# A change to a kernel

A Trainium2 kernel in Tile for eight cores. Each change is traced through the code before it is run; then its result is given, and at the end why.

## The inputs

From the reference program:

~~~python
D_MODEL = 1024
BATCH = 1
SEQ = 512
DEPTH = 2
GRID_W = 64
N_FOURIER_GROUPS = 4
FOURIER_GROUP_DIM = 128
D_FOURIER = N_FOURIER_GROUPS * FOURIER_GROUP_DIM
N_Q_HEADS = 8
N_KV_HEADS = 2
HEAD_DIM = 64
D_ATTN = N_Q_HEADS * HEAD_DIM
D_KV = N_KV_HEADS * HEAD_DIM
ROPE_AXIS_DIM = HEAD_DIM // 2
ROPE_THETA = 10000.0
Q_BLOCK = 128
D_GATE = D_MODEL
SPLITS = [D_FOURIER,
          D_FOURIER + D_ATTN,
          D_FOURIER + D_ATTN + D_KV,
          D_FOURIER + D_ATTN + 2 * D_KV,
          D_FOURIER + D_ATTN + 2 * D_KV + D_GATE]
D_IN_PROJ = D_FOURIER + D_ATTN + 2 * D_KV + 2 * D_GATE
PEER_HEADS = 8
PEER_N_KEYS = 128
PEER_N_EXPERTS = PEER_N_KEYS * PEER_N_KEYS
PEER_TOPK = 16
PEER_QUERY_DIM = 256
PEER_HALF = PEER_QUERY_DIM // 2
PEER_TOKEN_BLOCK = 128
DEEPNORM_ALPHA = (2.0 * DEPTH) ** 0.25
DEEPNORM_BETA = (8.0 * DEPTH) ** -0.25
LN_EPS = 1e-5
RMS_EPS = 1e-6
kernel_name = "hybrid_fnet_gqa_peer_deepnorm_encoder"
_drawn_inputs = setup_float32
def setup_float32(seed: int = 0) -> dict:
    key = jax.random.key(0)
    ks = jax.random.split(key, 20)
    nrm = jax.random.normal
    f32 = jnp.float32
    x = nrm(ks[0], (BATCH, SEQ, D_MODEL), f32)
    ln0_g = 1.0 + 0.02 * nrm(ks[1], (D_MODEL,), f32)
    ln0_b = 0.02 * nrm(ks[2], (D_MODEL,), f32)
    w_in = nrm(ks[3], (DEPTH, D_MODEL, D_IN_PROJ), f32) * D_MODEL ** -0.5
    b_gate = 0.01 * nrm(ks[4], (DEPTH, 2, D_MODEL), f32)
    q_norm_g = 1.0 + 0.02 * nrm(ks[5], (DEPTH, HEAD_DIM), f32)
    k_norm_g = 1.0 + 0.02 * nrm(ks[6], (DEPTH, HEAD_DIM), f32)
    w_branch_fourier = nrm(ks[7], (DEPTH, D_FOURIER, D_MODEL), f32) * D_FOURIER ** -0.5
    w_branch_attn = nrm(ks[8], (DEPTH, D_ATTN, D_MODEL), f32) * D_ATTN ** -0.5
    w_out = nrm(ks[9], (DEPTH, D_MODEL, D_MODEL), f32) * (DEEPNORM_BETA * D_MODEL ** -0.5)
    ln1_g = 1.0 + 0.02 * nrm(ks[10], (DEPTH, D_MODEL), f32)
    ln1_b = 0.02 * nrm(ks[11], (DEPTH, D_MODEL), f32)
    peer_w_query = nrm(ks[12], (DEPTH, D_MODEL, PEER_HEADS * PEER_QUERY_DIM), f32) * D_MODEL ** -0.5
    peer_sub_keys = nrm(ks[13], (DEPTH, PEER_HEADS, 2, PEER_N_KEYS, PEER_HALF), f32) * PEER_HALF ** -0.5
    peer_u = nrm(ks[14], (DEPTH, PEER_N_EXPERTS, D_MODEL), f32) * D_MODEL ** -0.5
    peer_v = nrm(ks[15], (DEPTH, PEER_N_EXPERTS, D_MODEL), f32) * (DEEPNORM_BETA * PEER_HEADS ** -0.5)
    ln2_g = 1.0 + 0.02 * nrm(ks[16], (DEPTH, D_MODEL), f32)
    ln2_b = 0.02 * nrm(ks[17], (DEPTH, D_MODEL), f32)
    return {"x": x, "ln0_g": ln0_g, "ln0_b": ln0_b, "w_in": w_in, "b_gate": b_gate,
            "q_norm_g": q_norm_g, "k_norm_g": k_norm_g,
            "w_branch_fourier": w_branch_fourier, "w_branch_attn": w_branch_attn,
            "w_out": w_out, "ln1_g": ln1_g, "ln1_b": ln1_b,
            "peer_w_query": peer_w_query, "peer_sub_keys": peer_sub_keys,
            "peer_u": peer_u, "peer_v": peer_v, "ln2_g": ln2_g, "ln2_b": ln2_b}
def setup_float32(seed=0):
    import zlib
    import numpy as np
    out = dict(_drawn_inputs(seed))
    spreads = {}
    factors = {'b_gate': 8.0, 'q_norm_g': 8.0, 'k_norm_g': 8.0}
    for name, (base, spread) in spreads.items():
        noise = np.random.default_rng([zlib.crc32(name.encode()), seed]).standard_normal(out[name].shape)
        drawn = base * np.exp(spread * noise) if base else spread * noise
        out[name] = __import__('jax').numpy.asarray(drawn.astype(out[name].dtype))
    for name, factor in factors.items():
        out[name] = (out[name] * factor).astype(out[name].dtype)
    return out
def setup_inputs():
    return {k: jnp.asarray(v).astype(jnp.bfloat16) for k, v in setup_float32(0).items()}
~~~

## The kernel

This version passes the check below. Parts that the changes do not touch are left out, as marked.

~~~python
import numpy as np
import ml_dtypes
from concourse import mybir
import concourse.bass as bass
F32 = mybir.dt.float32
BF = mybir.dt.bfloat16
I32 = mybir.dt.int32
ACT = mybir.ActivationFunctionType
ALU = mybir.AluOpType
AX = mybir.AxisListType
GROUPS = [list(range(8))]
ALPHA = float((2.0 * 2) ** 0.25)
SHARD = ("core_a", "core_b", "hbm")
def input_shard_spec():
    return {
        "x": (None, SHARD, None),
        "peer_u": (None, SHARD, None),
        "peer_v": (None, SHARD, None),
    }
def _tables():
    p = np.arange(128)[:, None, None]
    pos = (4 * np.arange(128)[None, None, :] + np.arange(4)[None, :, None])
# ... lines 23 to 31 left out
    row = np.repeat(np.arange(8, dtype=np.float32), 64)
    col = np.tile(np.arange(64, dtype=np.float32), 8)
# ... lines 34 to 38 left out
    sgn = np.tile(np.concatenate([-np.ones(16), np.ones(16)]), 2)[None]
# ... lines 40 to 42 left out
def kernel(tc, ins, outs):
    nc = tc.nc
    V, A, P, T = nc.vector, nc.scalar, nc.gpsimd, nc.tensor
# ... lines 46 to 51 left out
    LG = "gelu_and_others"
    L6 = "natural_log_exp_and_others"
    import contextlib
    with contextlib.ExitStack() as st:
# ... lines 56 to 63 left out
        ap_ = st.enter_context(tc.sbuf_pool(name="act", bufs=1))
# ... lines 65 to 69 left out
        def PA(name, dt=F32, n=512):
            return acc.tile([128, n], dt, name=name, tag="acc")
        def PG(name, dt=F32, n=512):
            return gps.tile([128, n], dt, name=name, tag="gps")
        def PT(name, dt=BF, n=1024):
            return tpp.tile([128, n], dt, name=name, tag="tp")
        def after(dma, inst):
            tc.add_manual_dep(dma.ins, inst.ins.name, mybir.DependencyInfo(mybir.DependencyClass.Sync, mybir.DependencyReason.DATA), reason="load behind a send")
        st.enter_context(tc.manual_schedule(engines={mybir.EngineType.PE, mybir.EngineType.Activation, mybir.EngineType.DVE, mybir.EngineType.SP}))
        x_sb = vst.tile([64, 1024], BF, name="x_sb", tag="vs")
        nc.sync.dma_start(out=x_sb[:], in_=ins["x"][0])
        ident = cst.tile([128, 128], BF, name="ident")
        A.dma_start(out=ident[:], in_=ident_d[:])
        A.preload_act_table_set(L6)
        prm0_raw = cst.tile([16, 128], BF, name="prm0_raw")
        nc.sync.dma_start(out=prm0_raw[0:8, :], in_=ins["ln0_g"].rearrange("(a p) -> a p", p=128))
        nc.sync.dma_start(out=prm0_raw[8:16, :], in_=ins["ln0_b"].rearrange("(a p) -> a p", p=128))
        prm_raw = cst.tile([64, 128], BF, name="prm_raw")
        for i, n in enumerate(("ln1_g", "ln1_b", "ln2_g", "ln2_b")):
            P.dma_start(out=prm_raw[i * 16:i * 16 + 16, :], in_=ins[n].rearrange("l (a p) -> (l a) p", p=128))
        bg_raw = cst.tile([4, 128], BF, name="bg_raw")
        gqk = cst.tile([128, 2, 2, 64], BF, name="gqk")
# ... lines 92 to 95 left out
        def load_wqk(l, dep=None):
            w = wsrc[l]
            wqk = wp.tile([128, 8, 640], BF, name="wqk")
            d = nc.sync.dma_start(out=wqk[:], in_=w[:, 512:1152].rearrange("(k p) c -> p k c", p=128))
            if dep is not None:
                after(d, dep)
            return wqk
        def load_front(l):
            w = wsrc[l]
            wf = wp.tile([128, 8, 128], BF, name="wf")
            nc.sync.dma_start(out=wf[:], in_=w[:, bass.ds(128 * (pid // 2), 128)].rearrange("(k p) c -> p k c", p=128))
            wv = wp.tile([128, 8, 64], BF, name="wv")
            nc.sync.dma_start(out=wv[:], in_=w[:, bass.ds(1152 + 64 * (pid // 4), 64)].rearrange("(k p) c -> p k c", p=128))
            return wv, wf
        def load_gates(l, dep=None):
            w = wsrc[l]
            wg = oha.tile([128, 8, 2, 128], BF, name="wg", tag="gsd")
            for g in range(2):
                d = nc.sync.dma_start(out=wg[:, :, g, :], in_=w[:, bass.ds(1280 + 1024 * g + 128 * pid, 128)].rearrange("(k p) c -> p k c", p=128))
                if dep is not None:
                    after(d, dep)
            return wg
        def mid_loader(l):
            wbo = big.tile([128, 16, 1024], BF, name="wbo", tag="big")
            wb, wo = wbo[:, 0:8], wbo[:, 8:16]
            def branch_weights(dep=None):
                for d in (nc.sync.dma_start(out=wb[0:64], in_=ins["w_branch_fourier"][l].rearrange("(r p) c -> p r c", p=64)),
                          nc.sync.dma_start(out=wb[64:128], in_=ins["w_branch_attn"][l].rearrange("(r p) c -> p r c", p=64))):
                    if dep is not None:
                        after(d, dep)
            def out_weights(k0, k1, dep=None):
                d = nc.sync.dma_start(out=wo[:, k0:k1], in_=ins["w_out"][l].rearrange("(k p) c -> p k c", p=128)[:, k0:k1])
                if dep is not None:
                    after(d, dep)
            return wb, wo, branch_weights, out_weights
        wqk = load_wqk(0)
        fd_t = cst.tile([128, 128], BF, name="fd_t")
        rope_t = cst.tile([128, 2, 64], F32, name="rope_t")
        for h in range(2):
            nc.sync.dma_start(out=rope_t[h * 64:h * 64 + 64], in_=rope_d[bass.ds(64 * pid, 64), :].rearrange("p (a c) -> p a c", a=2))
        front = load_front(0)
        nc.sync.dma_start(out=fd_t[:], in_=fd_d[:, bass.ds(128 * (pid % 2), 128)])
        for l in range(2):
            nc.sync.dma_start(out=bg_raw[2 * l:2 * l + 2, :], in_=ins["b_gate"][l, :, bass.ds(128 * pid, 128)])
        seq_t = cst.tile([128, 4, 2, 128], BF, name="seq_t")
        nc.sync.dma_start(out=seq_t[:], in_=seq_d[:].rearrange("p (m c q) -> p m c q", m=4, c=2))
        ones = cst.tile([128, 128], BF, name="ones")
        V.memset(ones[:], 1.0 / 1024.0)
        eps_ln = cst.tile([128, 1], F32, name="eps_ln")
        V.memset(eps_ln[:], 1e-5)
        eps_rms = cst.tile([128, 1], F32, name="eps_rms")
        V.memset(eps_rms[:], 1e-6)
        one_t = cst.tile([128, 1], F32, name="one_t")
        V.memset(one_t[:], 1.0)
        itr = cst.tile([128, 128, 8], BF, name="itr")
        P.iota(itr[:], pattern=[[1, 128], [0, 8]], base=0, channel_multiplier=0, allow_small_or_imprecise_dtypes=True)
        iti = cst.tile([128, 128], I32, name="iti")
# ... lines 153 to 155 left out
        prm = cst.tile([128, 80], F32, name="prm")
        V.tensor_copy(prm[:, 0:16], prm0_ps[:, :16])
        nbg = cst.tile([128, 4], F32, name="nbg")
        def bc(col):
            return prm[:, col * 8:col * 8 + 8].unsqueeze(2).to_broadcast([128, 8, 64])
        def load_peer(l, dep=None):
            wq = wp.tile([128, 8, 256], BF, name="wq")
            d1 = nc.sync.dma_start(out=wq[:], in_=ins["peer_w_query"][l][:, bass.ds(256 * pid, 256)].rearrange("(k p) c -> p k c", p=128))
            kraw = wp.tile([128, 2, 128], BF, name="kraw")
            d2 = nc.sync.dma_start(out=kraw[:], in_=ins["peer_sub_keys"][l, bass.ds(pid, 1)].rearrange("h s k j -> k (h s) j"))
            if dep is not None:
                after(d1, dep)
                after(d2, dep)
            return wq, kraw
        def u_loader(l):
            uT = big.tile([128, 16, 8, 128], BF, name="uT", tag="big")
            src = ins["peer_u"][l].rearrange("(j p) d -> p j d", p=128)
            raw = {}
            def load(j2, dep=None):
                raw[j2] = ust.tile([128, 2, 1024], BF, name="ur")
                d = nc.sync.dma_start(out=raw[j2][:], in_=src[:, 2 * j2:2 * j2 + 2, :])
                if dep is not None:
                    after(d, dep)
            def steps(j0, j1, act=False, ahead=True, dep=None):
                for j2 in range(j0, j1):
                    ur = raw.pop(j2)
# ... lines 182 to 194 left out
        def load_v(l, d2, dep=None):
            v = vst.tile([128, 16, 256], BF, name="v", tag="vs")
            d = nc.sync.dma_start(out=v[:], in_=ins["peer_v"][l].rearrange("(j p) d -> p j d", p=128)[:, :, d2 * 256:d2 * 256 + 256])
            if dep is not None:
                after(d, dep)
            return v
        def rope_tables(l):
            E = V if l == 0 else P
            gc = ap_.tile([128, 5, 64], F32, name="gc")
            gs = ap_.tile([128, 5, 64], F32, name="gs")
            for ps_, h0, n, q in ((slice(0, 64), 0, 5, 0), (slice(64, 128), 0, 3, 0), (slice(64, 128), 3, 2, 1)):
                hs = slice(h0, h0 + n)
                E.tensor_tensor(gc[ps_, hs, :], rope_t[ps_, 0].unsqueeze(1).to_broadcast([64, n, 64]),
                                gqk[ps_, l, q, :].unsqueeze(1).to_broadcast([64, n, 64]), op=ALU.mult)
                for a in range(2):
                    for h in range(2):
                        o0 = a * 32 + h * 16
                        s0 = a * 32 + (1 - h) * 16
                        E.tensor_tensor(gs[ps_, hs, o0:o0 + 16], rope_t[ps_, 1, o0:o0 + 16].unsqueeze(1).to_broadcast([64, n, 16]),
                                        gqk[ps_, l, q, s0:s0 + 16].unsqueeze(1).to_broadcast([64, n, 16]), op=ALU.mult)
            return gc, gs
        def residual_ln(xres, o, gcol, split, full=True):
            z = ap_.tile([128, 8, 64], F32, name="z")
            zb = ap_.tile([128, 8, 64], BF, name="zb", tag="zf")
            sq = ap_.tile([128, 8, 64], BF, name="sq", tag="xf")
            mom = PG("mom")
            for dst in (zb, z):
                for hh in range(2):
                    s = slice(hh * 4, hh * 4 + 4)
                    if xres is None:
                        V.tensor_copy(dst[:, s], o[:, s])
                    else:
                        V.scalar_tensor_tensor(dst[:, s], xres[:, s], ALPHA, o[:, s], op0=ALU.mult, op1=ALU.add)
                    if dst is zb:
                        A.activation(sq[:, s], zb[:, s], ACT.Square)
            for dt in range(8):
                T.matmul(mom[:, 0:64], ones[:], zb[:, dt, :], start=(dt == 0), stop=(dt == 7))
            for dt in range(8):
                T.matmul(mom[:, 64:128], ones[:], sq[:, dt, :], start=(dt == 0), stop=(dt == 7))
            musq = ap_.tile([128, 64], F32, name="musq")
            mus = ap_.tile([128, 64], F32, name="mus")
            rs = ap_.tile([128, 64], F32, name="rs")
            zc = ap_.tile([128, 8, 64], F32, name="zc", tag="zc")
            x32 = a2.tile([128, 8, 64], F32, name="x32")
            xhi = a2.tile([128, 8, 64], BF, name="xhi")
            xlo = ap_.tile([128, 8, 64], BF, name="xlo") if split else None
            hs = (slice(0, 4), slice(4, 8))
            def pb(col, s):
                return prm[:, col * 8 + s.start:col * 8 + s.stop].unsqueeze(2).to_broadcast([128, 4, 64])
            V.tensor_copy(mus[:], mom[:, 0:64])
            V.tensor_tensor(musq[:], mus[:], mus[:], op=ALU.mult)
            V.tensor_tensor(rs[:], mom[:, 64:128], musq[:], op=ALU.subtract)
            V.tensor_scalar(rs[:], rs[:], 0.0, None, op0=ALU.max)
            A.activation(rs[:], rs[:], ACT.Ln, bias=eps_ln[:])
            A.activation(rs[:], rs[:], ACT.Exp, scale=-0.5)
            for E, s in ((V, hs[0]), (P, hs[1])):
                E.tensor_tensor(zc[:, s], z[:, s], mus[:].unsqueeze(1).to_broadcast([128, 4, 64]), op=ALU.subtract)
                E.tensor_tensor(zc[:, s], zc[:, s], pb(gcol, s), op=ALU.mult)
            for s in hs:
                V.tensor_tensor(zc[:, s], zc[:, s], rs[:].unsqueeze(1).to_broadcast([128, 4, 64]), op=ALU.mult)
                if split:
                    V.tensor_tensor(x32[:, s], zc[:, s], pb(gcol + (2 if gcol else 1), s), op=ALU.add)
                    A.copy(xhi[:, s], x32[:, s])
                else:
                    V.tensor_tensor(xhi[:, s], zc[:, s], pb(gcol + (2 if gcol else 1), s), op=ALU.add)
            for s in hs:
                if split:
                    V.tensor_tensor(xlo[:, s], x32[:, s], xhi[:, s], op=ALU.subtract)
                elif full:
                    V.tensor_tensor(x32[:, s], zc[:, s], pb(gcol + (2 if gcol else 1), s), op=ALU.add)
            return x32, xhi, xlo
        def allgather_x(xo, stream):
            xa = ap_.tile([128, 8, 8, 64], BF, name="xa")
            with tc.collective(replica_groups=GROUPS, shared_outs=[xa[:]], sems=1, stream=stream) as cc:
                inc = cc.remote_dma_broadcast_einops(xa[:].rearrange("p r k t -> p r (k t)"), xo[:].rearrange("p k t -> p (k t)"),
                                                     remote_sem=cc.sems[0], repeat="R p f -> S p R f")
                cc.wait_inc(cc.sems[0], inc, acquire=[xa[:]])
            return xa, cc.last_trigger
        px = PT("px")
        for dt in range(8):
            T.transpose(px[:, dt * 64:dt * 64 + 64], x_sb[:, dt * 128:dt * 128 + 128], ident[:64, :64])
        x32, xhi, xlo = residual_ln(None, px[:, :512].rearrange("p (a b) -> p a b", a=8), 0, True)
        prm_ps = PT("prm_ps")
        T.transpose(prm_ps[:, :64], prm_raw[:], ident[:64, :64])
        V.tensor_copy(prm[:, 16:80], prm_ps[:, :64])
        V.tensor_scalar(gqk[:, :, 0, :], gqk[:, :, 0, :], 0.125, None, op0=ALU.mult)
        uT, u_steps = u_loader(0)
        for l in range(2):
            wv, wf = front
            xa, t_x = allgather_x(xhi, "x")
            if l == 0:
                gc, gs = rope_tables(0)
            pq = PA("pq")
            for i, xs in enumerate((xhi, xlo)):
                for dt in range(8):
                    for u in range(2):
# ... lines 291 to 293 left out
            sqq = ap_.tile([128, 5, 64], F32, name="sqq", tag="zc")
            A.activation(sqq[:], pq3, ACT.Square)
            ra = oha.tile([128, 5, 64], F32, name="ra", tag="ohA")
            rb = oha.tile([128, 10, 2, 16], F32, name="rb", tag="ohB")
# ... lines 298 to 300 left out
            ss = ap_.tile([128, 5], F32, name="ss")
# ... lines 302 to 307 left out
            rr = oha.tile([128, 5, 64], F32, name="rr", tag="ohB")
            V.tensor_tensor(rr[:], ra[:], ss[:].unsqueeze(2).to_broadcast([128, 5, 64]), op=ALU.mult)
            hl = ap_.tile([128, 5, 2, 64], BF, name="hl")
            A.copy(hl[:, :, 0, :], rr[:])
            V.tensor_tensor(hl[:, :, 1, :], rr[:], hl[:, :, 0, :], op=ALU.subtract)
            vsb = ap_.tile([128, 4, 64], BF, name="vsb")
            pvv = PA("pvv")[:, :256].rearrange("p (a b) -> p a b", a=4)
            for tt in range(4):
                for dt in range(8):
                    for u in range(2):
                        T.matmul(pvv[u * 64:u * 64 + 64, tt, :], xa[:, 2 * tt + u, dt, :], wv[:, dt, :], start=(dt == 0), stop=(dt == 7))
            ycat = ap_.tile([128, 512], BF, name="ycat")
            pxf = PA("pxf")
            for dt in range(8):
                T.matmul(pxf[:], wf[:, dt, :], xa[:, :, dt, :], start=(dt == 0), stop=(dt == 7))
            xf = ap_.tile([128, 512], BF, name="xf")
            A.copy(xf[:], pxf[:])
            A.copy(vsb[:], pvv)
            pqT = PG("pqT", BF, 1024)
            pkT = PG("pkT", BF, 1024)
            for h in range(8):
                b0 = 0 if h < 5 else 64
                T.transpose((pqT if h < 5 else pkT)[:, h * 64:h * 64 + 64], hl[b0:b0 + 64, h % 5].rearrange("p a c -> p (a c)"), ident[b0:b0 + 64, b0:b0 + 64])
            for i in range(4):
                for u in range(2):
                    T.transpose(pkT[u * 64:u * 64 + 64, 512 + i * 64:576 + i * 64], hl[64:128, 3 + i // 2, i % 2], ident[64:128, 64:128])
            sqk = oha.tile([128, 8, 3, 64], BF, name="sqk", tag="gsd")
            A.copy(sqk[:, 0:5, 0, :], pqT[:, 0:320].rearrange("p (s t) -> p s t", s=5))
            A.copy(sqk[:, 5:8, 0, :], pkT[:, 320:512].rearrange("p (s t) -> p s t", s=3))
            for kh in range(2):
                V.tensor_copy(sqk[:, 4 * kh:4 * kh + 4, 1:3, :], pkT[:, 512 + 128 * kh:640 + 128 * kh].rearrange("p (g t) -> p g t", g=2).unsqueeze(1).to_broadcast([128, 4, 2, 64]))
            rqk = grp.tile([128, 3, 8, 64], BF, name="rqk", tag="grt")
            with tc.collective(replica_groups=GROUPS, shared_outs=[rqk[:]], sems=1, stream="q") as cc:
                inc = cc.remote_dma_broadcast_einops(rqk[:], sqk[:], remote_sem=cc.sems[0], rearrange="R p S g t -> S p g R t")
                cc.wait_inc(cc.sems[0], inc, acquire=[rqk[:]])
            t_q = cc.last_trigger
            if l == 0:
                wb, wo, load_wb, load_wo = mid_loader(0)
                wg = load_gates(0, t_q)
                load_wb()
                load_wo(0, 4)
            else:
                wb, wo = mid1[0:2]
            ge = grp.tile([128, 2, 512], F32, name="ge", tag="grt")
            gate = oha.tile([128, 2, 512], BF, name="gate", tag="ohA")
            def gate_mm(g):
                pg = PA("pg")
                for dt in range(8):
                    T.matmul(pg[:], wg[:, dt, g, :], xa[:, :, dt, :], start=(dt == 0), stop=(dt == 7))
                return pg
            def gate_exp(g, pg):
                A.activation(ge[:, g, :], pg[:], ACT.Exp, bias=nbg[:, 2 * l + g:2 * l + g + 1], scale=-1.0)
            def gate_log():
                V.tensor_scalar(ge[:], ge[:], 3.0e38, None, op0=ALU.min)
                A.activation(ge[:], ge[:], ACT.Ln, bias=one_t[:])
                A.activation(gate[:], ge[:], ACT.Exp, scale=-1.0)
            if l == 0:
                bgp = PT("bgp")
                T.transpose(bgp[:, :4], bg_raw[:], ident[:4, :4])
                V.tensor_scalar(nbg[:], bgp[:, :4], -1.0, None, op0=ALU.mult)
            pz = PA("pz")
            for tt in range(4):
                T.matmul(pz[:, tt * 128:tt * 128 + 128], xf[:, tt * 128:tt * 128 + 128], fd_t[:], start=True, stop=True)
            zz = oha.tile([128, 2, 2, 128], F32, name="zz", tag="ohB")
            zp, zm = zz[:, 0], zz[:, 1]
            zs = ap_.tile([128, 4, 128], F32, name="zs", tag="zc")
# ... lines 374 to 376 left out
            ab = ap_.tile([128, 4, 128], BF, name="ab", tag="zf")
# ... lines 378 to 383 left out
            pT = grp.tile([128, 4, 4, 128], BF, name="pT", tag="grt")
            sc = [None] * 4
            prs = [None] * 4
            def score(qt):
                psc = PA("psc")
                for g in range(2):
                    T.matmul(psc[:], rqk[:, 0, 2 * qt:2 * qt + 2, :].rearrange("p a b -> p (a b)"), rqk[:, 1 + g].rearrange("p a b -> p (a b)"), start=(g == 0), stop=(g == 1))
                sc[qt] = psc
            def smax(qt):
                nb = a4.tile([128, 1], F32, name="nb")
                V.tensor_reduce(nb[:], sc[qt][:], axis=AX.X, op=ALU.max, negate=True)
                pr = a4.tile([128, 512], BF, name="pr")
                rsum = a4.tile([128, 1], F32, name="rsum")
                A.activation(pr[:], sc[qt][:], ACT.Exp, bias=nb[:], accum_out=rsum[:])
                prs[qt] = (pr, rsum)
            def norm(qt):
                pr, rsum = prs[qt]
                V.reciprocal(rsum[:], rsum[:])
                V.tensor_scalar(pr[:], pr[:], rsum[:], None, op0=ALU.mult)
                pp = PG("pp", BF, 1024)
                for s4 in range(4):
                    T.transpose(pp[:, s4 * 128:s4 * 128 + 128], pr[:, s4 * 128:s4 * 128 + 128], ident[:])
                return pp
            def unload(qt, pp, act=False):
                (A.copy if act else V.tensor_copy)(pT[:, :, qt, :], pp[:, :512].rearrange("p (a b) -> p a b", a=4))
            if l == 1:
                pg0 = gate_mm(0)
                gate_exp(0, pg0)
            for qt in range(4):
                score(qt)
            if l == 1:
                pg1 = gate_mm(1)
            smax(0)
            smax(1)
            smax(2)
            if l == 0:
                pg0 = gate_mm(0)
            p0 = norm(0)
            smax(3)
            p1 = norm(1)
            unload(0, p0)
            p2 = norm(2)
            unload(1, p1, True)
            if l == 0:
                gate_exp(0, pg0)
            else:
                gate_exp(1, pg1)
            p3 = norm(3)
            unload(2, p2)
            unload(3, p3, True)
            pyf = PA("pyf")
            for m in range(4):
                for h in range(2):
                    T.matmul(pyf[:64, m * 128:m * 128 + 128], ab[:, m, h * 64:h * 64 + 64], seq_t[:, m, h, :], start=(h == 0), stop=(h == 1))
            A.copy(ycat[0:64, :].rearrange("p (q m) -> p m q", m=4), pyf[:64, :].rearrange("p (m q) -> p m q", m=4))
            if l == 1:
                gate_log()
            pya = PA("pya")
            for s4 in range(4):
                T.matmul(pya[64:128, :], vsb[:, s4, :], pT[:, s4].rearrange("p a b -> p (a b)"), start=(s4 == 0), stop=(s4 == 3))
            if l == 0:
                pg1 = gate_mm(1)
            V.tensor_copy(ycat[64:128, :], pya[64:128, :])
            if l == 0:
                gate_exp(1, pg1)
            if l == 0:
                gate_log()
            else:
                u_steps(3, 4, True)
            yr = ap_.tile([128, 8, 64], BF, name="yr", tag="hl")
            with tc.collective(replica_groups=GROUPS, shared_outs=[yr[:]], sems=1, stream="y") as cc:
                inc = cc.remote_dma_broadcast_einops(yr[:], ycat[:].rearrange("p (s t) -> p s t", s=8), remote_sem=cc.sems[0], rearrange="R p S t -> S p R t")
                cc.wait_inc(cc.sems[0], inc, acquire=[yr[:]])
            gr = oha.tile([128, 8, 2, 64], BF, name="gr", tag="ohB")
            with tc.collective(replica_groups=GROUPS, shared_outs=[gr[:]], sems=1, stream="gate") as cc:
                inc = cc.remote_dma_broadcast_einops(gr[:], gate[:], remote_sem=cc.sems[0], rearrange="R p g (S t) -> S p R g t")
                cc.wait_inc(cc.sems[0], inc, acquire=[gr[:]])
            t_g = cc.last_trigger
            if l == 0:
                load_wo(4, 8, t_g)
                wq, kraw = load_peer(0)
                for j in range(3):
                    u_steps.load(j)
            pbf = PA("pbf").__getitem__(slice(None)).rearrange("p (a b) -> p a b", a=8)
            pba = PA("pba").__getitem__(slice(None)).rearrange("p (a b) -> p a b", a=8)
            for dt in range(8):
                for r in range(8):
                    T.matmul(pbf[:, dt, :], wb[0:64, r, dt * 128:dt * 128 + 128], yr[0:64, r, :], start=(r == 0), stop=(r == 7))
                    T.matmul(pba[:, dt, :], wb[64:128, r, dt * 128:dt * 128 + 128], yr[64:128, r, :], start=(r == 0), stop=(r == 7))
            if l == 1:
                u_steps(4, 5, True)
            m1 = ap_.tile([128, 8, 64], BF, name="m1", tag="xf")
            m2 = ap_.tile([128, 8, 64], BF, name="m2", tag="zf")
            mx = ap_.tile([128, 8, 64], BF, name="mx", tag="xlo")
            for hh in range(2):
# ... lines 479 to 481 left out
                V.tensor_tensor(mx[:, s], m1[:, s], m2[:, s], op=ALU.add)
            po = PA("po").__getitem__(slice(None)).rearrange("p (a b) -> p a b", a=8)
            for kh in range(2):
                for dt in range(8):
                    for k in range(kh * 4, kh * 4 + 4):
                        T.matmul(po[:, dt, :], wo[:, k, dt * 128:dt * 128 + 128], mx[:, k, :], start=(k == 0 and dt == 0), stop=(k == 7 and dt == 7))
            x1f, x1, _ = residual_ln(x32, po, 2 + l, False)
            if l == 1:
                u_steps(5, 6, True)
            else:
                u_steps(0, 1, True, False)
            tc.keep_in_program_order(A.preload_act_table_set(LG))
            xa1 = ap_.tile([128, 8, 8, 64], BF, name="xa")
            for h in range(2):
                ds = slice(h * 4, h * 4 + 4)
                with tc.collective(replica_groups=GROUPS, shared_outs=[xa1[:, :, ds]], sems=1, stream=("x", "y")[h]) as cc:
                    inc = cc.remote_dma_broadcast_einops(xa1[:, :, ds].rearrange("p r k t -> p r (k t)"), x1[:, ds].rearrange("p k t -> p (k t)"),
                                                         remote_sem=cc.sems[0], repeat="R p f -> S p R f")
                    cc.wait_inc(cc.sems[0], inc, acquire=[xa1[:, :, ds]])
            t_x1 = cc.last_trigger
            kT = ap_.tile([128, 2, 128], BF, name="kT")
            pk = PT("pk")
            for i in range(2):
                T.transpose(pk[:, i * 128:i * 128 + 128], kraw[:, i, :], ident[:])
            V.tensor_copy(kT[:].rearrange("p a b -> p (a b)"), pk[:, :256])
            if l == 0:
                u_steps(1, 3, False, False)
                u_steps.load(3, t_x1)
                u_steps.load(4)
                u_steps.load(5)
            else:
                u_steps(6, 8)
            qT = ap_.tile([128, 2, 512], BF, name="qT", tag="z")
            pqq = [PA("pqq"), PA("pqq")]
            for kh in range(2):
                for i in range(2):
                    for k in range(kh * 4, kh * 4 + 4):
                        T.matmul(pqq[i][:], wq[:, k, i * 128:i * 128 + 128], xa1[:, :, k, :], start=(k == 0), stop=(k == 7))
            A.copy(qT[:, 0, :], pqq[0][:])
            A.copy(qT[:, 1, 0:256], pqq[1][:, 0:256])
            V.tensor_copy(qT[:, 1, 256:512], pqq[1][:, 256:512])
            s1 = grp.tile([128, 8, 128], F32, name="s1", tag="grt")
            s2 = grp.tile([128, 8, 128], F32, name="s2", tag="grt")
            for b in range(2):
                pss = PG("pss").__getitem__(slice(None)).rearrange("p (a b) -> p a b", a=4)
                for i in range(4):
                    tt = b * 2 + i // 2
# ... lines 529 to 531 left out
            wt = wtp.tile([128, 16, 512], BF, name="wt")
            def u_mm(j0, j1):
                for j in range(j0, j1):
                    pu_ = PA("pact")
                    for dt in range(8):
                        T.matmul(pu_[:], uT[:, j, dt, :], xa1[:, :, dt, :], start=(dt == 0), stop=(dt == 7))
                    A.activation(wt[:, j, :], pu_[:], ACT.Gelu)
            if l == 1:
                vts = [load_v(l, 0, t_x1), load_v(l, 1, t_x1)]
            if l == 0:
                for j in range(3):
                    u_mm(j, j + 1)
                    u_steps(3 + j, 4 + j, True)
                u_mm(3, 4)
            else:
                u_mm(0, 4)
            tv = ap_.tile([128, 8, 16], F32, name="tv")
            for h4 in (range(0, 4), range(4, 8)):
                for i in h4:
# ... lines 551 to 555 left out
            ix = ap_.tile([128, 8, 16], I32, name="ix")
            tv_r, tv = tv, ap_.tile([128, 8, 16], F32, name="tvd")
            V.scalar_tensor_tensor(tv[:], tv_r[:], 0.0078125, tv_r[:, :, 0:1].to_broadcast([128, 8, 16]), op0=ALU.subtract, op1=ALU.subtract)
            V.tensor_scalar(ix[:], tv_r[:].bitcast(I32), 127, None, op0=ALU.bitwise_and)
            ixs = ap_.tile([128, 4, 16], I32, name="ixs")
# ... lines 561 to 563 left out
            NC_ = 54
            cv = ap_.tile([128, 4, NC_], F32, name="cv")
            ci = ap_.tile([128, 4, NC_], I32, name="ci")
# ... lines 567 to 595 left out
            t16 = ap_.tile([128, 4, 16], F32, name="t16")
            cv2 = ap_.tile([128, 4, NC_], F32, name="cv2", tag="ci")
# ... lines 598 to 603 left out
            ge16 = ap_.tile([128, 4, 16], F32, name="ge16")
            gsum = ap_.tile([128, 4], F32, name="gsum")
            th = ap_.tile([128, 4, 16], F32, name="th")
# ... lines 607 to 613 left out
            pay = ap_.tile([128, 4, 3, 16], BF, name="pay")
            i12 = ap_.tile([128, 2, 64], I32, name="i12")
# ... lines 616 to 624 left out
            psd = ap_.tile([48, 8, 64], BF, name="psd")
            V.tensor_copy(psd[:].rearrange("p s t -> p (s t)"), ppay[:48, :512])
            payT = ap_.tile([128, 3, 64], BF, name="payT")
# ... lines 628 to 633 left out
            def g_mult(c, jh):
                js = slice(jh * 8, jh * 8 + 8)
                V.tensor_tensor(wv_[:, js, :, c, :], wv_[:, js, :, c, :], grs[c][:, :, js, :].rearrange("p r j t -> p j r t"), op=ALU.mult)
# ... lines 637 to 646 left out
            JS = [(7 + i, 8 + i) for i in range(3)] + [(10, 10)] + [(10 + i, 11 + i) for i in range(3)] + [(13, 13)]
            if l == 1:
                JS = [(8 + i, 9 + i) for i in range(3)] + [(11, 11)] + [(11 + i, 12 + i) for i in range(3)] + [(14, 14)]
            for c in range(4):
                gsd = oha.tile([128, 128, 16], BF, name="gsd", tag="gsd")
                for e in range(2):
                    ohA = oha.tile([128, 128, 8], BF, name="ohA", tag="ohA")
                    ohB = oha.tile([128, 128, 8], BF, name="ohB", tag="ohB")
# ... lines 655 to 659 left out
                    for b in range(2):
                        pgm = PG("pgm")[:].rearrange("p (a b) -> p a b", a=4)
                        for i in range(4):
                            t = b * 4 + i
                            T.matmul(pgm[:, i, :], ohB[:, :, t], ohA[:, :, t], start=True, stop=True)
                        A.copy(gsd[:, :, e * 8 + b * 4:e * 8 + b * 4 + 4], pgm.rearrange("p a b -> p b a"))
                grt = grp.tile([128, 8, 16, 16], BF, name="grt", tag="grt")
                with tc.collective(replica_groups=GROUPS, shared_outs=[grt[:]], sems=1, stream="G%d" % (c % 2)) as cc:
# ... lines 668 to 673 left out
                if l == 0 and c == 0:
                    mid1 = mid_loader(1)
                    uT1, u_steps = u_loader(1)
                    for j in range(3):
                        u_steps.load(j, cc.last_trigger)
                if l == 0 and c == 3:
                    mid1[2](cc.last_trigger)
            u_mm(JS[-1][1], 16)
            tc.keep_in_program_order(A.preload_act_table_set(L6))
            if l == 0:
                uT = uT1
                u_steps(0, 1, True)
                mid1[3](0, 8)
                gc, gs = rope_tables(1)
            g_mult(2, 0)
# ... lines 689 to 691 left out
            ys = ap_.tile([128, 8, 64], BF, name="ys", tag="ycat")
            def reduce_y(yp, d2, i0, i1, stream):
                with tc.collective(replica_groups=GROUPS, shared_outs=[ys[:]], shared_ins=[yp[:]], sems=1, stream=stream) as cc:
                    inc = cc.remote_dma_broadcast_einops(ys[:, 2 * d2 + i0:2 * d2 + i1, :], yp[:, i0:i1], remote_sem=cc.sems[0], reduce="R p c (S t) -> S p c t", op=ALU.add)
                    cc.wait_inc(cc.sems[0], inc, acquire=[ys[:]], acquire_for_writing=[yp[:]])
                return cc
            for d2 in range(4):
                vt = vts[d2]
                yp = a2.tile([128, 2, 512], BF, name="yp")
                for i in range(2):
# ... lines 702 to 707 left out
                    else:
                        A.copy(yp[:, i, 0:256], pv[:, 0:256])
                        V.tensor_copy(yp[:, i, 256:512], pv[:, 256:512])
                    if d2 == 3:
# ... lines 712 to 714 left out
                if d2 == 0 and l == 0:
                    wq, kraw = load_peer(1)
                    wg = load_gates(1)
                if d2 < 3:
                    reduce_y(yp, d2, 0, 2, "rs%d" % (d2 % 2))
            if l == 0:
                u_steps(1, 2, False, True, cc.last_trigger)
            x32, xhi, xlo = residual_ln(x1f, ys, 6 + l, l == 0, False)
            if l == 0:
                u_steps(2, 3, True)
        fo = oha.tile([64, 2, 512], BF, name="fo", tag="gsd")
        fa = big.tile([64, 2, 8, 512], BF, name="fa", tag="big")
        for h in range(2):
            pout = PT("pout")
            for i in range(4):
                T.transpose(pout[:64, i * 128:i * 128 + 128], xhi[:, h * 4 + i, :], ident[:])
            V.tensor_copy(fo[:, h, :], pout[:64, :512])
            with tc.collective(replica_groups=GROUPS, shared_outs=[fa[:, h]], sems=1, stream="o%d" % h) as cc:
                inc = cc.remote_dma_broadcast_einops(fa[:, h], fo[:, h, :], remote_sem=cc.sems[0], repeat="R p f -> S p R f")
                cc.wait_inc(cc.sems[0], inc, acquire=[fa[:, h]])
            nc.sync.dma_start(out=outs[0][0].rearrange("(r p) d -> p r d", p=64)[:, :, h * 512:h * 512 + 512], in_=fa[:, h])
~~~

## The check

Each version is built for the chip and then run in the instruction-level simulator with its race detector on. The run must end, and the outputs must be finite and agree with the reference within bounds. A version can fail by a data race, a semaphore race, a deadlock, NaN or inf, wrong values, a read of memory that it has not written, or a refusal by the build. The simulator fills memory that was never written with NaN and refuses most reads of bytes that still belong to an earlier tile. Tile gives a tile its slot at its first write; tiles of one tag take their slots in the order in which the code first writes them, while other ready work may be reordered; a deadlock over slots is found when the kernel is built. The race detector takes semaphore waits and drains, with what follows from them, as order. Queue order serves between TensorE's matmuls and transposes, except in the row-tile case below; on another engine it does not order a compute instruction's write after an earlier compute instruction's read, whatever the distance. It also counts as data races, when nothing orders them, two engines on one PSUM bank and 32-partition quadrant, reads included; two matmuls from different row tiles of one tiling mode into one bank and quadrant; and two Pool instructions in which different Q7 cores both read or both write the same 16 partitions, the cores being counted from each operand's start partition. A wait on an engine's compute instruction covers its earlier compute instructions. Most reads of SBUF or PSUM bytes last written under another tensor's name are refused, padding included.

## Change 1, to the kernel above

~~~diff
--- before.py
+++ after.py
@@ -118,11 +118,11 @@
         def mid_loader(l):
             wbo = big.tile([128, 16, 1024], BF, name="wbo", tag="big")
             wb, wo = wbo[:, 0:8], wbo[:, 8:16]
-            def branch_weights(dep=None):
-                for d in (nc.sync.dma_start(out=wb[0:64], in_=ins["w_branch_fourier"][l].rearrange("(r p) c -> p r c", p=64)),
-                          nc.sync.dma_start(out=wb[64:128], in_=ins["w_branch_attn"][l].rearrange("(r p) c -> p r c", p=64))):
-                    if dep is not None:
-                        after(d, dep)
+            def branch_weights(part, r0, r1, dep=None):
+                src = ins[("w_branch_fourier", "w_branch_attn")[part]][l].rearrange("(r p) c -> p r c", p=64)
+                d = nc.sync.dma_start(out=wb[part * 64:part * 64 + 64, r0:r1], in_=src[:, r0:r1])
+                if dep is not None:
+                    after(d, dep)
             def out_weights(k0, k1, dep=None):
                 d = nc.sync.dma_start(out=wo[:, k0:k1], in_=ins["w_out"][l].rearrange("(k p) c -> p k c", p=128)[:, k0:k1])
                 if dep is not None:
@@ -213,7 +213,12 @@
                         E.tensor_tensor(gs[ps_, hs, o0:o0 + 16], rope_t[ps_, 1, o0:o0 + 16].unsqueeze(1).to_broadcast([64, n, 16]),
                                         gqk[ps_, l, q, s0:s0 + 16].unsqueeze(1).to_broadcast([64, n, 16]), op=ALU.mult)
             return gc, gs
-        def residual_ln(xres, o, gcol, split, full=True):
+        def warm(n):
+            if n:
+                d = PG("dmy")
+                for _ in range(n):
+                    T.matmul(d[:], ident[:], itr[:, 0:64, :].rearrange("p a b -> p (a b)"), start=True, stop=True)
+        def residual_ln(xres, o, gcol, split, full=True, fill=0):
             z = ap_.tile([128, 8, 64], F32, name="z")
             zb = ap_.tile([128, 8, 64], BF, name="zb", tag="zf")
             sq = ap_.tile([128, 8, 64], BF, name="sq", tag="xf")
@@ -231,6 +236,7 @@
                 T.matmul(mom[:, 0:64], ones[:], zb[:, dt, :], start=(dt == 0), stop=(dt == 7))
             for dt in range(8):
                 T.matmul(mom[:, 64:128], ones[:], sq[:, dt, :], start=(dt == 0), stop=(dt == 7))
+            warm(fill)
             musq = ap_.tile([128, 64], F32, name="musq")
             mus = ap_.tile([128, 64], F32, name="mus")
             rs = ap_.tile([128, 64], F32, name="rs")
@@ -273,7 +279,7 @@
         px = PT("px")
         for dt in range(8):
             T.transpose(px[:, dt * 64:dt * 64 + 64], x_sb[:, dt * 128:dt * 128 + 128], ident[:64, :64])
-        x32, xhi, xlo = residual_ln(None, px[:, :512].rearrange("p (a b) -> p a b", a=8), 0, True)
+        x32, xhi, xlo = residual_ln(None, px[:, :512].rearrange("p (a b) -> p a b", a=8), 0, True, True, 7)
         prm_ps = PT("prm_ps")
         T.transpose(prm_ps[:, :64], prm_raw[:], ident[:64, :64])
         V.tensor_copy(prm[:, 16:80], prm_ps[:, :64])
@@ -283,7 +289,13 @@
             wv, wf = front
             xa, t_x = allgather_x(xhi, "x")
             if l == 0:
+                wb, wo, load_wb, load_wo = mid_loader(0)
+                wg = load_gates(0, t_x)
+                load_wb(0, 0, 4)
                 gc, gs = rope_tables(0)
+            else:
+                wb, wo = mid1[0:2]
+                u_steps.load(5, t_x)
             pq = PA("pq")
             for i, xs in enumerate((xhi, xlo)):
                 for dt in range(8):
@@ -323,38 +335,32 @@
             xf = ap_.tile([128, 512], BF, name="xf")
             A.copy(xf[:], pxf[:])
             A.copy(vsb[:], pvv)
+            pkT = PG("pkT", BF, 1024)
             pqT = PG("pqT", BF, 1024)
-            pkT = PG("pkT", BF, 1024)
+            for i in range(4):
+                for u in range(2):
+                    T.transpose(pkT[u * 64:u * 64 + 64, i * 64:64 + i * 64], hl[64:128, 3 + i // 2, i % 2], ident[64:128, 64:128])
             for h in range(8):
                 b0 = 0 if h < 5 else 64
-                T.transpose((pqT if h < 5 else pkT)[:, h * 64:h * 64 + 64], hl[b0:b0 + 64, h % 5].rearrange("p a c -> p (a c)"), ident[b0:b0 + 64, b0:b0 + 64])
-            for i in range(4):
-                for u in range(2):
-                    T.transpose(pkT[u * 64:u * 64 + 64, 512 + i * 64:576 + i * 64], hl[64:128, 3 + i // 2, i % 2], ident[64:128, 64:128])
+                T.transpose(pqT[:, h * 64:h * 64 + 64], hl[b0:b0 + 64, h % 5].rearrange("p a c -> p (a c)"), ident[b0:b0 + 64, b0:b0 + 64])
             sqk = oha.tile([128, 8, 3, 64], BF, name="sqk", tag="gsd")
-            A.copy(sqk[:, 0:5, 0, :], pqT[:, 0:320].rearrange("p (s t) -> p s t", s=5))
-            A.copy(sqk[:, 5:8, 0, :], pkT[:, 320:512].rearrange("p (s t) -> p s t", s=3))
             for kh in range(2):
-                V.tensor_copy(sqk[:, 4 * kh:4 * kh + 4, 1:3, :], pkT[:, 512 + 128 * kh:640 + 128 * kh].rearrange("p (g t) -> p g t", g=2).unsqueeze(1).to_broadcast([128, 4, 2, 64]))
+                V.tensor_copy(sqk[:, 4 * kh:4 * kh + 4, 1:3, :], pkT[:, 128 * kh:128 + 128 * kh].rearrange("p (g t) -> p g t", g=2).unsqueeze(1).to_broadcast([128, 4, 2, 64]))
+            A.copy(sqk[:, :, 0, :], pqT[:, 0:512].rearrange("p (s t) -> p s t", s=8))
             rqk = grp.tile([128, 3, 8, 64], BF, name="rqk", tag="grt")
             with tc.collective(replica_groups=GROUPS, shared_outs=[rqk[:]], sems=1, stream="q") as cc:
                 inc = cc.remote_dma_broadcast_einops(rqk[:], sqk[:], remote_sem=cc.sems[0], rearrange="R p S g t -> S p g R t")
                 cc.wait_inc(cc.sems[0], inc, acquire=[rqk[:]])
             t_q = cc.last_trigger
             if l == 0:
-                wb, wo, load_wb, load_wo = mid_loader(0)
-                wg = load_gates(0, t_q)
-                load_wb()
+                load_wb(0, 4, 8, t_q)
+                load_wb(1, 0, 8)
                 load_wo(0, 4)
-            else:
-                wb, wo = mid1[0:2]
             ge = grp.tile([128, 2, 512], F32, name="ge", tag="grt")
             gate = oha.tile([128, 2, 512], BF, name="gate", tag="ohA")
-            def gate_mm(g):
-                pg = PA("pg")
-                for dt in range(8):
+            def gate_mm(g, pg, d0=0, d1=8):
+                for dt in range(d0, d1):
                     T.matmul(pg[:], wg[:, dt, g, :], xa[:, :, dt, :], start=(dt == 0), stop=(dt == 7))
-                return pg
             def gate_exp(g, pg):
                 A.activation(ge[:, g, :], pg[:], ACT.Exp, bias=nbg[:, 2 * l + g:2 * l + g + 1], scale=-1.0)
             def gate_log():
@@ -406,50 +412,46 @@
                 return pp
             def unload(qt, pp, act=False):
                 (A.copy if act else V.tensor_copy)(pT[:, :, qt, :], pp[:, :512].rearrange("p (a b) -> p a b", a=4))
-            if l == 1:
-                pg0 = gate_mm(0)
-                gate_exp(0, pg0)
+            def attend(qt):
+                for s4 in range(4):
+                    T.matmul(pya[64:128, qt * 128:qt * 128 + 128], vsb[:, s4, :], pT[:, s4, qt], start=(s4 == 0), stop=(s4 == 3))
+            pg = PA("pg")
+            gate_mm(0, pg)
+            gate_exp(0, pg)
             for qt in range(4):
                 score(qt)
-            if l == 1:
-                pg1 = gate_mm(1)
             smax(0)
             smax(1)
             smax(2)
-            if l == 0:
-                pg0 = gate_mm(0)
-            p0 = norm(0)
-            smax(3)
-            p1 = norm(1)
-            unload(0, p0)
-            p2 = norm(2)
-            unload(1, p1, True)
-            if l == 0:
-                gate_exp(0, pg0)
-            else:
-                gate_exp(1, pg1)
-            p3 = norm(3)
-            unload(2, p2)
-            unload(3, p3, True)
-            pyf = PA("pyf")
+            pyf = PT("pyf", F32, 512)
             for m in range(4):
                 for h in range(2):
                     T.matmul(pyf[:64, m * 128:m * 128 + 128], ab[:, m, h * 64:h * 64 + 64], seq_t[:, m, h, :], start=(h == 0), stop=(h == 1))
+            pg = PA("pg")
+            gate_mm(1, pg, 0, 2)
+            p0 = norm(0)
+            smax(3)
+            gate_mm(1, pg, 2, 5)
+            p1 = norm(1)
+            unload(0, p0)
+            gate_mm(1, pg, 5, 8)
+            p2 = norm(2)
+            unload(1, p1, True)
+            pya = PA("pya")
+            attend(0)
+            p3 = norm(3)
+            unload(2, p2)
+            attend(1)
+            unload(3, p3, True)
+            attend(2)
+            V.tensor_copy(ycat[64:128, 0:256], pya[64:128, 0:256])
             A.copy(ycat[0:64, :].rearrange("p (q m) -> p m q", m=4), pyf[:64, :].rearrange("p (m q) -> p m q", m=4))
+            attend(3)
+            V.tensor_copy(ycat[64:128, 256:512], pya[64:128, 256:512])
+            gate_exp(1, pg)
+            gate_log()
             if l == 1:
-                gate_log()
-            pya = PA("pya")
-            for s4 in range(4):
-                T.matmul(pya[64:128, :], vsb[:, s4, :], pT[:, s4].rearrange("p a b -> p (a b)"), start=(s4 == 0), stop=(s4 == 3))
-            if l == 0:
-                pg1 = gate_mm(1)
-            V.tensor_copy(ycat[64:128, :], pya[64:128, :])
-            if l == 0:
-                gate_exp(1, pg1)
-            if l == 0:
-                gate_log()
-            else:
-                u_steps(3, 4, True)
+                u_steps(3, 4, True, False)
             yr = ap_.tile([128, 8, 64], BF, name="yr", tag="hl")
             with tc.collective(replica_groups=GROUPS, shared_outs=[yr[:]], sems=1, stream="y") as cc:
                 inc = cc.remote_dma_broadcast_einops(yr[:], ycat[:].rearrange("p (s t) -> p s t", s=8), remote_sem=cc.sems[0], rearrange="R p S t -> S p R t")
@@ -459,11 +461,20 @@
                 inc = cc.remote_dma_broadcast_einops(gr[:], gate[:], remote_sem=cc.sems[0], rearrange="R p g (S t) -> S p R g t")
                 cc.wait_inc(cc.sems[0], inc, acquire=[gr[:]])
             t_g = cc.last_trigger
+            if l == 1:
+                u_steps.load(6, t_g)
             if l == 0:
                 load_wo(4, 8, t_g)
                 wq, kraw = load_peer(0)
                 for j in range(3):
                     u_steps.load(j)
+            def key_t():
+                kT = ap_.tile([128, 2, 128], BF, name="kT")
+                pk = PT("pk")
+                for i in range(2):
+                    T.transpose(pk[:, i * 128:i * 128 + 128], kraw[:, i, :], ident[:])
+                V.tensor_copy(kT[:].rearrange("p a b -> p (a b)"), pk[:, :256])
+                return kT
             pbf = PA("pbf").__getitem__(slice(None)).rearrange("p (a b) -> p a b", a=8)
             pba = PA("pba").__getitem__(slice(None)).rearrange("p (a b) -> p a b", a=8)
             for dt in range(8):
@@ -471,6 +482,7 @@
                     T.matmul(pbf[:, dt, :], wb[0:64, r, dt * 128:dt * 128 + 128], yr[0:64, r, :], start=(r == 0), stop=(r == 7))
                     T.matmul(pba[:, dt, :], wb[64:128, r, dt * 128:dt * 128 + 128], yr[64:128, r, :], start=(r == 0), stop=(r == 7))
             if l == 1:
+                kT = key_t()
                 u_steps(4, 5, True)
             m1 = ap_.tile([128, 8, 64], BF, name="m1", tag="xf")
             m2 = ap_.tile([128, 8, 64], BF, name="m2", tag="zf")
@@ -499,18 +511,14 @@
                                                          remote_sem=cc.sems[0], repeat="R p f -> S p R f")
                     cc.wait_inc(cc.sems[0], inc, acquire=[xa1[:, :, ds]])
             t_x1 = cc.last_trigger
-            kT = ap_.tile([128, 2, 128], BF, name="kT")
-            pk = PT("pk")
-            for i in range(2):
-                T.transpose(pk[:, i * 128:i * 128 + 128], kraw[:, i, :], ident[:])
-            V.tensor_copy(kT[:].rearrange("p a b -> p (a b)"), pk[:, :256])
-            if l == 0:
+            if l == 0:
+                kT = key_t()
                 u_steps(1, 3, False, False)
                 u_steps.load(3, t_x1)
                 u_steps.load(4)
                 u_steps.load(5)
             else:
-                u_steps(6, 8)
+                u_steps(6, 7, False, False)
             qT = ap_.tile([128, 2, 512], BF, name="qT", tag="z")
             pqq = [PA("pqq"), PA("pqq")]
             for kh in range(2):
@@ -544,7 +552,9 @@
                     u_steps(3 + j, 4 + j, True)
                 u_mm(3, 4)
             else:
-                u_mm(0, 4)
+                u_mm(0, 2)
+                u_steps(7, 8, True)
+                u_mm(2, 4)
             tv = ap_.tile([128, 8, 16], F32, name="tv")
             for h4 in (range(0, 4), range(4, 8)):
                 for i in h4:
@@ -677,7 +687,8 @@
                     for j in range(3):
                         u_steps.load(j, cc.last_trigger)
                 if l == 0 and c == 3:
-                    mid1[2](cc.last_trigger)
+                    mid1[2](0, 0, 8, cc.last_trigger)
+                    mid1[2](1, 0, 8)
             u_mm(JS[-1][1], 16)
             tc.keep_in_program_order(A.preload_act_table_set(L6))
             if l == 0:
@@ -721,7 +732,7 @@
                 u_steps(1, 2, False, True, cc.last_trigger)
             x32, xhi, xlo = residual_ln(x1f, ys, 6 + l, l == 0, False)
             if l == 0:
-                u_steps(2, 3, True)
+                u_steps(2, 3, True, False)
         fo = oha.tile([64, 2, 512], BF, name="fo", tag="gsd")
         fa = big.tile([64, 2, 8, 512], BF, name="fa", tag="big")
         for h in range(2):
~~~

### Trace

1. Hunks in order, no judgement.
   - `branch_weights(part, r0, r1, dep)`: part of `wb`, 64 partitions, SP DMA.
   - `warm(n)`: tile `dmy` (tag gps), n matmuls of `ident` by `itr`. `residual_ln` gains `fill`, 7 for the first call.
   - l=0: `mid_loader(0)`, `load_gates(0, t_x)` and `load_wb(0, 0, 4)` move ahead of `pq`. l=1: `u_steps.load(5, t_x)`.
   - `pkT`/`pqT` swap places. All eight query transposes go to `pqT`, key transposes to `pkT` columns 0:256. One ACT copy fills `sqk[:, :, 0, :]`.
   - `load_wb(0, 4, 8, t_q)`, `load_wb(1, 0, 8)`. `gate_mm` takes `pg, d0, d1`.
   - Attention block: `attend(qt)` in quarters, `pyf` in tag tp as F32 512, gate matmuls between softmax steps, `pya` unloaded in halves.
   - `steps(3, 4)` without look-ahead, then `load(6, t_g)`; `key_t()`; `steps` 6 and 7 split; `mid1[2]` called twice; `steps(2, 3)` without look-ahead.

2. `branch_weights`. l=0 writes part 0 with r 0:4 and 4:8 and part 1 with r 0:8; l=1 writes both parts with 0:8. The readers `wb[0:64, r]` and `wb[64:128, r]`, r = 0..7, meet only written bytes, under `wbo`.

3. `warm`. Is `itr` written? `P.iota(itr[:], ...)` stands before the first `residual_ln` and Tile orders the read after it. `itr[:, 0:64, :]` flattens to 64*8 = 512 columns, and `dmy` is 512 fp32 = 2 KiB, one bank. No read of `dmy` follows, and its slot frees after the seventh matmul. K=128 fits `ident`.

4. Earlier `wg`. Tag gsd now sees `wg` then `sqk` at l=0. Could `sqk` starve behind a live `wg`? At l=1 the earlier code already wrote `wg` at the end of l=0, then `sqk`, and its `gate_mm(1)` stood behind scores that need `rqk`, hence `sqk`; with one slot that would be a cycle at build. The pool therefore holds at least two, and the new l=0 order has the same need. `wbo` is still first written before `uT` in tag big.

5. Transposes. For `pkT`, every source is `hl[64:128, ...]`, so all eight use row tile 64; outputs land at partitions u*64, columns i*64. The V copy reads `pkT[:, 128*kh:128+128*kh]`, i.e. 0:128 and 128:256, all written.

6. Now `pqT`: `T.transpose(pqT[:, h * 64:h * 64 + 64], hl[b0:b0 + 64, h % 5]..., ident[b0:b0 + 64, b0:b0 + 64])`, with `b0 = 0 if h < 5 else 64`.
   - h=0: operands start at partition 0, K=64, output 128 partitions, columns 0:64.
   - h=4: still partition 0, columns 256:320.
   - h=5: `hl[64:128, 0]`, row tile 64, columns 320:384.
   - h=7: row tile 64, columns 448:512.

   The tile is 1024 bf16 = 2 KiB, one bank, and each output covers all four quadrants. So h=0..4 and h=5..7 are TensorE writes from two row tiles of one tiling mode (64 rows by 128 columns) into the same bank and quadrants.

7. Question: does anything order h=4 before h=5? Both read `hl`, already complete by the V subtract that writes `hl[:, :, 1, :]`, so h=5 has no new wait. Both run on PE, where Tile puts only queue order between two TensorE instructions. The Trainium skill's page on PSUM says different row tiles cannot access one bank at the same time and that software must synchronise them; two such writes raise the collision error or give wrong sums. Its TensorE page has MATMULs of distinct row groups starting about 4 ns apart. Disjoint columns do not help, since the conflict is by bank and quadrant. The removed line `(pqT if h < 5 else pkT)` had sent the two row tiles to different tiles, hence different banks. No printed line closes the pair, so it is open in both layers.

8. The remaining transposes around it: the last `pkT` transpose and h=0 write different tiles, thus different banks. `sqk[:, :, 0, :]` reads `pqT[:, 0:512]`, fully written; 8*64 matches.

9. Attention block. `pT[:, s4, qt]` is [128, 128], written by `unload(qt)`, which precedes `attend(qt)` in the text for each qt (unload 0 before attend 0, unload 3 before attend 3). `start` at s4=0 clears the bits of the bank's upper quadrants, but earlier quarters are already complete, so their data stay. Does `V.tensor_copy(ycat[64:128, 0:256], pya[64:128, 0:256])` meet `attend(3)` in one bank? These are two engines within one tensor, where Tile serialises same-bank pairs: the copy follows `attend(2)` and `attend(3)` follows the copy. That one holds.

10. `pg` of gate 1 stays open over `norm` and `attend`, but those write other tiles, so its bits survive until dt=7. `gate_exp(0, pg)` is issued before `pg` is rebound. ACT order is gate_exp 0, exponentials, unload 1, unload 3, `ycat`, gate_exp 1; none waits on a later PE item. `ge` before `pT` in tag grt is the order l=1 already used. `pyf` as F32 512 is one bank, read before the next `PT`.

11. Look-ahead loads: the bodies of `steps` and `u_loader` are partly left out. The removed look-aheads and the explicit loads 5 and 6 fit a distance of three: 5 replaces the one of `steps(2, 3)`, 6 that of `steps(3, 4)`. `key_t()` reads `kraw` loaded earlier, and `kT` is defined before the score matmuls on both layers.

12. Weighing: steps 2 to 5 and 8 to 11 show nothing open on the printed lines. Step 7 is independent of the schedule: PE keeps text order and h=4, h=5 are adjacent with no wait, met first at l=0. The forecast is a data race between matmuls of row tiles 0 and 64 in the bank of `pqT`.

Verdict before the run: it fails with a data race (chance of passing: 4 in 100).

### Result

The version failed with a data race.

~~~text
concourse.bass_interp.WorkerRaceCondition: Worker process crashed during simulation: 1 (exit code 1), 2 (exit code 1), 3 (exit code 1), 4 (exit code 1), 5 (exit code 1), 6 (exit code 1), 7 (exit code 1), 8 (exit code 1)
Worker 1 raised bass_rust.PsumBankConflict: PSUM bank conflict (core 0): PE WRITE(pqT_422) and the earlier PE WRITE(pqT_422) both use PSUM bank 5, partitions 0-31, and nothing orders them: the earlier instruction is PE instruction #300 and engine PE is only synchronized with PE instructions through #130. PSUM collision: two Tensor Engine matmuls from different row tiles (stationary operands at SBUF partitions 0 and 64, tiling mode 64x128) write the same PSUM bank quadrant (partitions 0-127 and 0-127) without ordering. The PE array runs different row tiles of one tiling mode concurrently; on tr [cut]
Prior Instruction I-435 :  PE Matmult out=[dt.bfloat16@pqT_422_set+256:[[1024, 128], [1, 64]]] in=[dt.bfloat16@ident_142_set:[[128, 64], [1, 64]], dt.bfloat16@hl_339_set+512:[[640, 64], [1, 128]]] start_tensor_calc=True stop_tensor_calc=True is_transpose=True tile_size=(64, 128) tile_position=(0, 0) ldweights=False  layer=timed_kernel
Current Instruction I-436 :  PE Matmult out=[dt.bfloat16@pqT_422_set+320:[[1024, 128], [1, 64]]] in=[dt.bfloat16@ident_142_set+8256:[[128, 64], [1, 64]], dt.bfloat16@hl_339_set+40960:[[640, 64], [1, 128]]] start_tensor_calc=True stop_tensor_calc=True is_transpose=True tile_size=(64, 128) tile_position=(64, 0) ldweights=False  layer=timed_kernel
Prior Instruction Traceback:
File "kernel.py", line 345, in kernel
T.transpose(pqT[:, h * 64:h * 64 + 64], hl[b0:b0 + 64, h % 5].rearrange("p a c -> p (a c)"), ident[b0:b0 + 64, b0:b0 + 64])
~~~

## Trying a fix

Steps 6 and 7 found it: I-435 is h=4 (`ident` partition 0, column 256), I-436 is h=5 (partition 64, column 320), both in `pqT_422`, bank 5. The repair can give row tile 64 another bank; `pkT` columns 320:512 are free and already row tile 64.

~~~diff
--- before.py
+++ after.py
@@ -343,9 +343,10 @@
             for h in range(8):
                 b0 = 0 if h < 5 else 64
-                T.transpose(pqT[:, h * 64:h * 64 + 64], hl[b0:b0 + 64, h % 5].rearrange("p a c -> p (a c)"), ident[b0:b0 + 64, b0:b0 + 64])
+                T.transpose((pqT if h < 5 else pkT)[:, h * 64:h * 64 + 64], hl[b0:b0 + 64, h % 5].rearrange("p a c -> p (a c)"), ident[b0:b0 + 64, b0:b0 + 64])
             sqk = oha.tile([128, 8, 3, 64], BF, name="sqk", tag="gsd")
             for kh in range(2):
                 V.tensor_copy(sqk[:, 4 * kh:4 * kh + 4, 1:3, :], pkT[:, 128 * kh:128 + 128 * kh].rearrange("p (g t) -> p g t", g=2).unsqueeze(1).to_broadcast([128, 4, 2, 64]))
-            A.copy(sqk[:, :, 0, :], pqT[:, 0:512].rearrange("p (s t) -> p s t", s=8))
+            A.copy(sqk[:, 0:5, 0, :], pqT[:, 0:320].rearrange("p (s t) -> p s t", s=5))
+            A.copy(sqk[:, 5:8, 0, :], pkT[:, 320:512].rearrange("p (s t) -> p s t", s=3))
             rqk = grp.tile([128, 3, 8, 64], BF, name="rqk", tag="grt")
             with tc.collective(replica_groups=GROUPS, shared_outs=[rqk[:]], sems=1, stream="q") as cc:
~~~

`pqT` now takes only row tile 0 and `pkT` only row tile 64, in two banks. Keys fill `pkT` columns 0:256 and h=5..7 fill 320:512, so nothing overlaps, and the two copies cover all eight slots of `sqk`. ACT and Vector both read `pkT`, which Tile serialises within one tensor. The remaining risk is a later fault that the early stop hid, in the new load order or the rearranged attention block; the trace found none. Chance of passing: 86 in 100.

The patched version passed the check.

The run confirms that separate tiles for row tiles 0 and 64 cure the fault; no hunk was tested alone, and the patched version was not run on a chip. The patch gives up the single ACT copy. Also, h=5..7 now share the bank of `pkT`, so the Vector copies of the keys wait for those transposes too, and the two engines' reads of it are serialised. The rest of the change stays.

## Why change 1 failed

The deciding rule, in the Trainium skill's PSUM page, is that different row tiles of one tiling mode may not write one bank and quadrant unordered; disjoint columns do not separate them. Before the change `(pqT if h < 5 else pkT)`, with `pkT` fed only from `hl[64:128, ...]`, kept one row tile per tile. A chip can be harmed too: the page reports a collision error or wrong sums. This kernel on a chip was not run.

The trace in hindsight. The forecast was right, and steps 6 and 7 decided it. One clause of step 10 is false, without effect on the forecast: `pg` of gate 1 is not open over `attend`, because `gate_mm(1, pg, 5, 8)` closes its group before `norm(2)` and `attend(0)`; it is open only over `norm(0)` and `norm(1)`. Step 4's claim that the pool "holds at least two" was inferred from the earlier order, since the pool's lines are left out. Step 11's "distance of three" also rested on the partly left-out bodies of `steps` and `u_loader`. The patched version keeps the early `wg`, `warm`, the split `attend` and the new load order and passed, so those doubts close for the check. Step 12 named no second fault, and none showed.

To carry over. When a change merges transposes or matmuls into one PSUM tile, list each one's stationary start partition. Two row tiles of one tiling mode that share a bank and quadrant need a wait or an explicit drain between them, or separate tiles, even at disjoint columns.
